# A change to a kernel

A Trainium2 kernel in Tile. Each change is traced through the code before it is run; then its result is given, and at the end why.

## The inputs

From the reference program:

~~~python
D_MODEL = 1024
BATCH = 1
SEQ = 512
DEPTH = 2
GRID_W = 64
CTX_LEN = 256
HEAD_DIM = 64
A_HEADS = (D_MODEL // HEAD_DIM) // 2
A_KV_HEADS = 2
A_WIDTH = A_HEADS * HEAD_DIM
B_HEADS = (D_MODEL // HEAD_DIM) // 2
B_WIDTH = B_HEADS * HEAD_DIM
DECAY_LORA = 64
ICLR_LORA = 64
GATE_LORA = 128
C_HEADS = D_MODEL // HEAD_DIM
C_KV_HEADS = 4
C_WIDTH = C_HEADS * HEAD_DIM
WINDOW = 128
Q_BLOCK = 128
D_FF = 2816
N_MOD = 9
ROPE_THETA = 10000.0
EPS = 1e-6
GN_EPS = 64e-5
NEG_BIG = -1e30
A_COLS = A_WIDTH + 2 * A_KV_HEADS * HEAD_DIM
A_SPLITS = (A_WIDTH, A_WIDTH + A_KV_HEADS * HEAD_DIM)
RWKV_COLS = 3 * B_WIDTH + 2 * DECAY_LORA + 2 * ICLR_LORA + GATE_LORA
RWKV_SPLITS = (B_WIDTH, 2 * B_WIDTH, 3 * B_WIDTH, 3 * B_WIDTH + 2 * DECAY_LORA,
               3 * B_WIDTH + 2 * DECAY_LORA + 2 * ICLR_LORA)
EVEN_COLS = A_COLS + RWKV_COLS
ODD_COLS = C_WIDTH + 2 * C_KV_HEADS * HEAD_DIM
ODD_SPLITS = (C_WIDTH, C_WIDTH + C_KV_HEADS * HEAD_DIM)
def setup_inputs(seed: int = 0) -> dict:
    key = jax.random.key(seed)
    ks = iter(jax.random.split(key, 32))
    nrm = lambda shape, s: s * jax.random.normal(next(ks), shape, jnp.float32)
    uni = lambda shape, lo, hi: jax.random.uniform(next(ks), shape, jnp.float32, lo, hi)
    n_even = (DEPTH + 1) // 2
    n_odd = DEPTH // 2
    D = D_MODEL
    return {
        "x": nrm((BATCH, SEQ, D), 1.0),
        "c": nrm((BATCH, D), 1.0),
        "ctx": nrm((BATCH, CTX_LEN, D), 1.0),
        "c_ctx": nrm((D,), 1.0),
        "w_mod": nrm((DEPTH, D, N_MOD * D), 0.5 * D ** -0.5),
        "b_mod": nrm((DEPTH, N_MOD * D), 0.02),
        "ffn_in": nrm((DEPTH, 2, D, 2 * D_FF), D ** -0.5),
        "ffn_out": nrm((DEPTH, 2, D_FF, D), D_FF ** -0.5),
        "even_w_in": nrm((n_even, D, EVEN_COLS), D ** -0.5),
        "even_w_out": nrm((n_even, A_WIDTH + B_WIDTH, D), (A_WIDTH + B_WIDTH) ** -0.5),
        "q_gain": 1.0 + nrm((n_even, HEAD_DIM), 0.05),
        "k_gain": 1.0 + nrm((n_even, HEAD_DIM), 0.05),
        "rwkv_mu": uni((n_even, 2, RWKV_COLS), 0.0, 0.5),
        "rwkv_w0": uni((n_even, 2, B_WIDTH), -4.0, 1.0),
        "rwkv_w2": nrm((n_even, 2, DECAY_LORA, B_WIDTH), 0.1),
        "rwkv_a0": nrm((n_even, 2, B_WIDTH), 0.5),
        "rwkv_a2": nrm((n_even, 2, ICLR_LORA, B_WIDTH), 0.1),
        "rwkv_g2": nrm((n_even, GATE_LORA, B_WIDTH), GATE_LORA ** -0.5),
        "rwkv_k_k": 0.85 + nrm((n_even, B_WIDTH), 0.05),
        "rwkv_k_a": 1.0 + nrm((n_even, B_WIDTH), 0.05),
        "rwkv_r_k": nrm((n_even, B_HEADS, HEAD_DIM), 0.1),
        "rwkv_gn_w": 1.0 + nrm((n_even, B_WIDTH), 0.05),
        "rwkv_gn_b": nrm((n_even, B_WIDTH), 0.02),
        "odd_w_in": nrm((n_odd, D, ODD_COLS), D ** -0.5),
        "odd_w_out": nrm((n_odd, C_WIDTH, D), C_WIDTH ** -0.5),
        "sink": nrm((n_odd, C_HEADS), 1.0),
        "final_gain": 1.0 + nrm((D,), 0.05),
    }
def setup_inputs(seed=0):
    import zlib
    import numpy as np
    out = dict(_drawn_inputs(seed))
    spreads = {}
    factors = {'q_gain': 8.0,
     'k_gain': 8.0,
     'rwkv_w2': 4.328,
     'rwkv_k_k': 6.825,
     'rwkv_k_a': 5.184,
     'rwkv_gn_w': 8.0,
     'rwkv_gn_b': 32.859,
     'sink': 8.0}
    for name, (base, spread) in spreads.items():
        noise = np.random.default_rng([zlib.crc32(name.encode()), seed]).standard_normal(out[name].shape)
        drawn = base * np.exp(spread * noise) if base else spread * noise
        out[name] = __import__('jax').numpy.asarray(drawn.astype(out[name].dtype))
    for name, factor in factors.items():
        out[name] = (out[name] * factor).astype(out[name].dtype)
    return out
~~~

## The kernel

This version passes the check below. Parts that the changes do not touch are left out, as marked.

~~~python
import itertools
import math
from contextlib import ExitStack, nullcontext
from types import SimpleNamespace
import numpy as np
import concourse.bass as bass
import concourse.tile as tile
from concourse import mybir
F32 = mybir.dt.float32
F32R = mybir.dt.float32r
I32 = mybir.dt.int32
AF = mybir.ActivationFunctionType
# ... lines 13 to 16 left out
P = 128
D = 1024
KD = 8
NL = 512
NC = 256
# ... lines 22 to 25 left out
NEG = -1e30
# ... lines 27 to 43 left out
        self.name, self.T = name, T
        self.done = set()
        self.h, self.g = "h" + name, "pL" if name == "L" else "gC"
    def use(self, wp, tp, banks, acc=None, lock=False):
        self.wp, self.tp, self.banks, self.acc, self.lock = wp, tp, itertools.cycle(banks), acc, lock
class Kernel:
    def __init__(self, tc, aps, stop=None):
        self.tc, self.nc, self.aps, self.stop = tc, tc.nc, aps, stop
        self.L, self.C = Stream("L", NL), Stream("C", NC)
        self.tasks, self.spare, self.parts, self.queue = [], [], None, []
        self.open = self.pause = False
        self.free, self.jobs, self.early, self.due = [], [], [], None
# ... lines 56 to 58 left out
    def t(self, pool, shape, tag, dtype=F32, **kw):
        return pool.tile(shape, dtype, tag=tag, name=tag, **kw)
    def small(self, tag, bufs, pool=None):
        return self.t(pool or self.tp, [P, 256], tag, bufs=bufs)
    def bank(self, tag="d"):
        n = 512 * self.sbanks if tag == "s" else 512
        return self.ps.tile([P, n], F32, tag=tag, name=tag, bufs=self.banks[tag])[:, :512]
# ... lines 66 to 72 left out
    def pair(self, s, tag, dtype=F32R):
        if tag == "hC":
            if not self.spare:
                x = self.t(self.ap, [P, 2, 2, s.T], tag, dtype)
                self.spare = [(x[:, i, 0], x[:, i, 1]) for i in (1, 0)]
            return self.spare.pop()
        x = self.t(self.ap, [P, 2, s.T], tag, dtype)
        return x[:, 0], x[:, 1]
    def split(self, src, hi, lo, eng=None):
        self.nc.scalar.activation(hi, src, AF.Copy)
        (eng or self.nc.vector).tensor_tensor(lo, src, hi.bitcast(F32), op=ALU.subtract)
    def weights(self, src, n, s):
        nc, pool = self.nc, s.wp
        out = []
        for c in range(0, n, 512):
            w = min(512, n - c)
            if self.early:
                raw = self.early.pop(0)
            else:
                raw = self.t(pool, [P, 512], "raw", bufs=4 if pool is self.wp else 3)
                nc.sync.dma_start(raw[:, :w], src[:, c : c + w])
            hi = self.t(pool, [P, 512], "whi", F32R, bufs=3)
            lo = self.t(pool, [P, 512], "wlo", F32R, bufs=3)
            self.split(raw[:, :w], hi[:, :w], lo[:, :w])
            out += [(hi[:, i : i + P], lo[:, i : i + P]) for i in range(0, w, P)]
        return out
    def mm3(self, out, w, mh, ml, first, last):
        mm = self.nc.tensor.matmul
        mm(out, w[0], mh, start=first, stop=False)
        mm(out, w[0], ml, start=False, stop=False)
        mm(out, w[1], mh, start=False, stop=last)
    def go(self, gen):
        try:
            while True:
                next(gen)
        except StopIteration as e:
            return e.value
    def spawn(self, gen):
        self.parts.append([0.5, self.clock, gen])
    def later(self, gen):
        if self.parts is None:
            self.go(gen)
        else:
            self.queue.append(gen)
# ... lines 117 to 123 left out
    def rest(self):
        if self.pause:
            yield "rest"
    def merge(self, *gens, keep=None):
        gens += (keep,) if keep else ()
        self.parts, self.clock = [[rank, 0.0, gen] for rank, gen in enumerate(gens)], 0.0
        owed = 0.0
        with self.tc.manual_schedule(engines={mybir.EngineType.PE}):
            while self.parts:
                self.pause = keep is not None and len(self.parts) == 1
                ready = [p for p in self.parts if p[1] <= self.clock]
                if not ready:
                    self.clock = min(p[1] for p in self.parts)
                    continue
                p = min(ready, key=lambda p: p[0])
                if keep is not None and owed > 0:
                    p = next((q for q in ready if q[2] is keep), p)
                try:
                    with self.tc.high_priority(self.urgent[p[2]]) if p[2] in self.urgent else nullcontext():
                        step = next(p[2])
                except StopIteration:
                    self.parts.remove(p)
                    continue
                if step == "rest":
                    if len(self.parts) == 1:
                        break
                elif step is None:
                    p[1] = self.clock + 0.2
                else:
                    self.clock += step[0]
                    owed = min(owed + self.share * step[0], 2) - (step[0] if p[2] is keep else 0)
                    p[1] = self.clock + step[1] * 1.32
        self.parts, self.pause = None, False
# ... lines 157 to 160 left out
    def background(self, n):
        self.credit = min(self.credit + n, 5)
        for _ in range(min(int(self.credit), len(self.tasks) + 1) if self.started else 0):
            self.credit -= 1
            rest, self.due = self.due, self.tasks.pop(0)() if self.tasks else None
            if rest:
                rest()
    def load(self, pool, name, shape):
        x = self.t(pool, shape, name)
        self.nc.scalar.dma_start(x, self.aps[name])
        return x
    def constants(self):
        nc, cp = self.nc, self.cp
        self.par = par = self.load(cp, "par", [P, NPAR + 1])
        self.ident = self.load(cp, "ident", [P, P])
# ... lines 176 to 178 left out
        for i, v in enumerate((EPS, GN_EPS, -0.5)):
            nc.vector.memset(self.cols[:, i : i + 1 if i < 2 else 6], v)
        self.eps, self.gneps, self.mhalf = self.cols[:, 0:1], self.cols[:, 1:2], self.cols[:, 2:6]
        self.bones = self.load(cp, "bones", [P, P])
        self.ident2 = self.t(cp, [P, 64], "ident2")
        for q in (slice(0, 64), slice(64, 128)):
# ... lines 185 to 190 left out
        nc.vector.tensor_tensor(self.mu, par[:, C_MU0 : C_MU0 + 15], par[:, C_MU1 : C_MU1 + 15], op=ALU.add)
        ts(self.mu, self.mu, -1.0, 1.0, op0=ALU.mult, op1=ALU.add)
        self.half = self.t(cp, [P, 16], "half")
        ts(self.half, par[:, C_W0 : C_W0 + 16], 0.5, None, op0=ALU.mult)
        self.ka1 = self.t(cp, [P, 4], "ka1")
        ts(self.ka1, par[:, C_KA : C_KA + 4], -1.0, 1.0, op0=ALU.mult, op1=ALU.add)
        self.mods = {(l, s): self.t(cp, [P, 9, KD], f"mod{l}{s.name}") for l in (0, 1) for s in (self.L, self.C)}
    def silu2(self, x, th):
        self.nc.scalar.activation(th, x, AF.Tanh, scale=0.5)
        self.nc.vector.scalar_tensor_tensor(x, th, 1.0, x, op0=ALU.add, op1=ALU.mult)
    def mod_load(self, l, n, tag):
# ... lines 202 to 235 stand in the diff
            if v and l == 1 and i >= 5:
                continue
            out = self.mods[l, s][:, i, ns]
            e = v and eng or nc.vector
            sl = slice(8 * i + ns.start, 8 * i + ns.stop)
            e.tensor_tensor(out, self.modacc[:, l, v, sl], self.bmod[:, l, sl], op=ALU.add)
            if i % 3 == 1:
                e.tensor_scalar(out, out, 1.0, None, op0=ALU.add)
            elif i in (2, 8):
# ... lines 245 to 252 stand in the diff
            out += [lambda i=i, n=n, m=m: task(i, n, m) for n in range(8 * i, 8 * i + 8, m)]
        return out
    def rstd(self, sums, n, scale, eps, thread="d"):
        r = self.t(self.tp, [P, 4], "r" + thread, bufs=2)[:, :n]
        self.nc.scalar.activation(r, sums, AF.Identity, scale=scale, bias=eps)
        self.nc.gpsimd.tensor_tensor(r, r, self.mhalf[:, :n], op=ALU.pow)
        return r
    def spread(self, out, r):
        m = out.shape[0]
        for a in range(out.shape[1] // P):
            self.nc.tensor.matmul(out[:, a * P : (a + 1) * P], r[a].to_broadcast([P, m]), self.ident, start=True, stop=True)
    def square(self, s, d, eng):
        if d == 0:
            s.sq = [s.acc()]
            x = s.sq[0]
        else:
            x = self.t(s.tp, [P, 512], "sq", bufs=2 if s.tp is self.tp else 1)[:, : s.T]
        self.nc.scalar.activation(x, s.X[d], AF.Square)
        if d == KD - 1:
            s.sq.append(x)
        elif d:
            eng.tensor_tensor(s.sq[0], s.sq[0], x, op=ALU.add)
    def rms(self, s):
        nc, nt = self.nc, s.T // P
        tag = None
        if s.lock:
            ps, tag = yield from self.scores()
            sums, out = ps[:, 512 : 512 + nt], ps[:, : s.T]
        else:
            sums = self.bank_of(s)[:, :nt]
            out = self.bank_of(s)[:, : s.T]
        for a in range(nt):
            for i, x in enumerate(s.sq):
                nc.tensor.matmul(sums[:, a : a + 1], x[:, a * P : (a + 1) * P], self.ones, start=i == 0, stop=i == 1)
        r = self.rstd(sums, nt, 1.0 / D, self.eps, s.name)
        yield 0.43 * nt, 1.5
        self.spread(out, [r[:, a : a + 1] for a in range(nt)])
        yield 0.22 * nt, 0.4
        return out, tag
    def head_rms(self, ps, sq, scale, eps, thread, wide=None):
        nc = self.nc
        for a in (0, 1):
            nc.tensor.matmul(ps[:, 256 + 2 * a : 258 + 2 * a], sq[:, a * P : (a + 1) * P], self.bones[:, 0:P:64], start=True, stop=True)
        r = self.rstd(ps[:, 256:260], 4, scale, eps, thread)
# ... lines 297 to 301 left out
        else:
            nc.scalar.activation(wide.rearrange("p (a c) -> p a c", c=64), r.unsqueeze(2).to_broadcast([P, 4, 64]), AF.Copy)
# ... lines 304 to 308 left out
    def modulate(self, s, l, i, k, r, out):
        nc, m = self.nc, self.mods[l, s]
        shift, scale = m[:, i, k : k + 1], m[:, i + 1, k : k + 1]
        if k % 2 == 0:
            s.x = self.pair(s, s.g, F32)
        x = s.x[k % 2]
        nc.vector.scalar_tensor_tensor(x, s.X[k], scale, r, op0=ALU.mult, op1=ALU.mult)
        nc.scalar.activation(out[0], x, AF.Identity, bias=shift)
        nc.vector.scalar_tensor_tensor(out[1], x, shift, out[0].bitcast(F32), op0=ALU.add, op1=ALU.subtract)
    def norm_mod(self, s, l, i):
        out = [self.pair(s, s.h) for _ in range(KD)]
        yield 0, 1.7
        r, tag = yield from self.rms(s)
        for k in range(KD):
            self.modulate(s, l, i, k, r, out[k])
            yield 0, s.T / 450
        if tag:
            self.free.append(tag)
        yield 0, 1
        return out
    def ffn(self, l, f, streams, hs=None, bg=(0, 0), into=None):
        nc, aps = self.nc, self.aps
        i0 = 0 if f == 0 else 6
        start = hs is not None
        if hs is None:
            hs = {}
            for s in streams:
                hs[s] = yield from self.norm_mod(s, l, i0)
        win, wout = aps["ffn_in"][l, f], aps["ffn_out"][l, f]
        alone = len(streams) == 1
        ws = streams[0]
        for m0, part in PARTS:
            G = {s: [] for s in streams}
            for mi in range(part):
                pt = {}
                for s in streams:
                    if s is self.L:
                        pt[s] = (self.bank_of(s), self.bank_of(s))
                    else:
# ... lines 348 to 370 stand in the diff
                    nc.scalar.activation(a, pg, AF.Tanh, scale=0.5)
                    nc.vector.scalar_tensor_tensor(a, a, 1.0, pg, op0=ALU.add, op1=ALU.mult)
                    nc.vector.tensor_tensor(a, a, pu, op=ALU.mult)
                    G[s].append(self.pair(s, s.g))
                    self.split(a, *G[s][mi])
                if alone:
                    yield from self.rest()
            last = m0 + part == NM
            for ss in [(s,) for s in streams[::-1]] if last else [streams]:
                X = {s: s.X for s in ss}
                if last and into and self.L in ss:
                    self.L.X = yield from into()
                for d in range(KD):
                    w = self.weights(wout[d][:, m0 * P : (m0 + part) * P], part * P, ws)
                    for s in ss:
                        po = self.bank_of(s)[:, : s.T]
                        for mi in range(part):
                            self.mm3(po, w[mi], *G[s][mi], mi == 0, mi == part - 1)
                        yield s.T * part / 800, 0
                        gate = self.mods[l, s][:, i0 + 2, d : d + 1]
                        nc.vector.scalar_tensor_tensor(s.X[d], po, gate, X[s][d], op0=ALU.mult, op1=ALU.add)
                        if last:
                            self.square(s, d, nc.gpsimd)
                    self.background(bg[1])
                    if alone:
                        yield from self.rest()
                if last:
                    ss[0].done.add((l, f))
    def project(self, src, hs, s, use, wait=False):
        w = self.weights(src, 1024, s)
        pt = self.bank_of(s)[:, : s.T]
        for k in range(KD):
            self.mm3(pt, w[k], *hs[k], k == 0, k == KD - 1)
            if k % 2 and k < KD - 1:
# ... lines 405 to 407 left out
        post = use(pt)
# ... lines 409 to 411 left out
        yield from self.rest()
    def project2(self, jobs, hs, s):
        pts = [self.bank_of(s)[:, : s.T] for _ in jobs]
        for k0 in (0, 4):
            for (src, _), pt in zip(jobs, pts):
                w = self.weights(src[:, k0 * P :], 512, s)
                for k in range(k0, k0 + 4):
                    self.mm3(pt, w[k - k0], *hs[k], k == 0, k == KD - 1)
                    if k % 2:
                        yield s.T / 400, 0
        for (_, use), pt in zip(jobs, pts):
            post = use(pt)
# ... lines 424 to 426 left out
        yield from self.rest()
    def w_out(self, src, os, s, l, part=slice(0, KD)):
        n = part.stop - part.start
        for d in range(KD):
            w = self.weights(src[d][:, part.start * P : part.stop * P], n * P, s)
            pt = self.bank_of(s)[:, : s.T]
            for k in range(n):
                self.mm3(pt, w[k], *os[part.start + k], k == 0, k == n - 1)
# ... lines 435 to 437 left out
            self.nc.vector.scalar_tensor_tensor(s.X[d], pt, gate, s.X[d], op0=ALU.mult, op1=ALU.add)
            if part.stop == KD:
                self.square(s, d, self.nc.gpsimd)
            yield from self.rest()
    def block_sum(self, x, thread):
        ps = self.bank(thread)[:, :256]
        self.nc.tensor.matmul(ps, self.bones, x, start=True, stop=True)
        return ps
    def rotate(self, x, off):
        nc = self.nc
        sw = self.small("sw", 2)
        sl = slice(off, off + 256)
# ... lines 450 to 453 left out
    def keys(self, x, row, kh, kl):
        nc = self.nc
        src = x[row : row + 64]
        nc.scalar.activation(kh[0:64], src, AF.Copy)
        nc.scalar.activation(kh[64:128], src, AF.Copy)
        hb = kh[row : row + 64].bitcast(F32)
        nc.vector.tensor_tensor(kl[0:64], src, hb, op=ALU.subtract)
        nc.vector.tensor_tensor(kl[64:128], src, hb, op=ALU.subtract)
    def queries(self, x):
        out = []
        for half, r, o in ((0, 0, 64), (1, 64, 0)):
            q = self.t(self.rp, [P, 256], f"q{half}", F32R, bufs=self.qbufs)
            self.nc.scalar.activation(q[r : r + 64], x[r : r + 64], AF.Copy)
            self.nc.vector.tensor_tensor(q[o : o + 64], x[r : r + 64], q[r : r + 64].bitcast(F32), op=ALU.subtract)
            out.append(q)
        return out
    def tokens(self, pt, out):
        nc = self.nc
        xs = []
        for off in range(0, pt.shape[1], 256):
            xs.append(self.small("x", 4))
            nc.scalar.activation(xs[-1], pt[:, off : off + 256], AF.Copy)
        return self.tokens2(xs, out)
    def tokens2(self, xs, out):
        nc = self.nc
        yield 0, 1
        if self.banks.get("o"):
            ps, tag = self.bank("o"), None
# ... lines 482 to 489 left out
        if tag:
            self.free.append(tag)
# ... lines 492 to 512 left out
    def a_prepare(self, s, pt, gain, ys, use=None):
# ... lines 514 to 532 left out
    def a_heads(self, q, kv, keys, V, dst):
# ... lines 534 to 537 left out
        for h in (0, 1):
            n = 0
            for kh, kl in keys:
                T = kh.shape[1]
# ... lines 542 to 555 left out
        nc, T = self.nc, s.T
        mu0, mu1 = (self.par[:, b + c : b + c + 1] for b in (C_MU0, C_MU1))
        nc.scalar.activation(f, pt, AF.Copy, scale=self.mu[:, c : c + 1])
        nc.vector.scalar_tensor_tensor(f[:, 1:], pt[:, : T - 1], mu0, f[:, 1:], op0=ALU.mult, op1=ALU.add)
        nc.vector.scalar_tensor_tensor(f[:, : T - 1], pt[:, 1:], mu1, f[:, : T - 1], op0=ALU.mult, op1=ALU.add)
    def rwkv_keys(self, u, off):
# ... lines 562 to 564 left out
        sq = self.small("xg", 1)
# ... lines 566 to 569 left out
    def rwkv_prepare(self, u):
# ... lines 571 to 605 left out
        act(tw, tw, AF.Exp, scale=0.5 * DECAY)
# ... lines 607 to 618 left out
        u.A = A = u.tile()
        gt(b24(A[:, :, 0]), two4(u.nkk), prv, op=ALU.mult)
        gt(b24(A[:, :, 1]), two4(u.r), cur, op=ALU.mult)
        for e, q, _ in HALVES:
# ... lines 623 to 627 left out
    def rwkv_inverse(self, u):
        nc, BK, A, t0 = self.nc, u.BK, u.A, u.t0
        tt, mm, act = nc.vector.tensor_tensor, nc.tensor.matmul, nc.scalar.activation
        PL = u.tile().rearrange("p (z b) a t -> p z (b a t)", z=2)
        PT, LV = b8(PL[:, 0]), PL[:, 1]
        u.PT, u.LV = PT, b8(LV)
        act(PT, self.ident2.unsqueeze(1).to_broadcast([P, 8, 64]), AF.Copy)
        u.X = X = (u.tile(), u.tile())
# ... lines 636 to 647 left out
        T = b8(self.wide("ta"))
# ... lines 649 to 653 left out
        ps = self.bank("g")
        same = t0[0] == t0[1]
# ... lines 656 to 707 left out
    def rwkv_blocks(self, u, S, Sout):
        nc, rp, W, A, X, PT, UV, tok = self.nc, self.rp, u.W, u.A, u.X, u.PT, u.UV, u.tok
# ... lines 710 to 763 left out
    def rwkv_read(self, j, g2, y, r, k, v, sg, out):
# ... lines 765 to 769 left out
        sq = self.small("xy", 2)
        nc.scalar.activation(sq, y, AF.Square)
        yield 0.4, 1.2
        ps = self.bank("c")
        rms = self.head_rms(ps, sq, 1.0 / 64, self.gneps, "g")
# ... lines 775 to 785 left out
    def even_features(self, s, hs):
        nc, win = self.nc, self.aps["even_in"]
# ... lines 788 to 804 left out
    def even_qkv(self, s, hs):
        nc, win = self.nc, self.aps["even_in"]
# ... lines 807 to 816 left out
        def last():
            yield from self.project(win[3], hs, s, queries(3), wait=True)
            self.later(self.mark(s, "qkv"))
        return [
            self.project(win[4], hs, s, lambda pt: self.a_prepare(
                s, pt, self.par[:, C_KG : C_KG + 1], [self.small("x", 4) for _ in offs], keys), wait=True),
            self.project(win[5], hs, s, lambda pt: self.tokens(pt, self.V[:, t0 : t0 + s.T // P]), wait=True),
            *(self.project(win[i], hs, s, queries(i), wait=True) for i in range(3)),
# ... lines 825 to 830 left out
        while not all(name in s.done for s, name in conds):
            yield None
    def even_attend(self, s):
        tiles = range(6) if s is self.L else range(4, 6)
# ... lines 835 to 926 left out
    def odd_keys(self, s, hs):
        nc, win = self.nc, self.aps["odd_in"]
        s.K = {}
        def place():
            if s is self.C:
                return self.pair(s, "aC")
            x = self.t(self.ap, [P, 2, 2, NC], "hC", F32R)
            return [x[:, z].rearrange("p a t -> p (a t)") for z in (0, 1)]
        def keys(c):
            def use(pt):
                for kv in (0, 1):
                    s.K[2 * c + kv] = place()
                for off in range(0, s.T, 256):
                    x = self.small("x", 4)
                    nc.scalar.activation(x, pt[:, off : off + 256], AF.Copy)
# ... lines 942 to 946 left out
        jobs = [(win[8 + c], keys(c)) for c in (0, 1)]
        jobs += [(win[10 + c], lambda pt, c=c: self.tokens(pt, s.V[:, c])) for c in (0, 1)]
        yield from self.project2(jobs[:2], hs, s)
        yield from self.project2(jobs[2:], hs, s)
    def odd_queries(self, hs):
        nc, win, L = self.nc, self.aps["odd_in"], self.L
        L.o = []
        def heads(i):
            def use(pt):
                L.o.append(self.pair(L, "pL"))
                x = flat(self.t(self.ap, [P, 2, NC], "gC"))
                xs = [x[:, off : off + 256] for off in (0, 256)]
                nc.scalar.activation(x, pt, AF.Copy)
# ... lines 960 to 963 left out
        def rows(i, xs):
            for h, x in enumerate(xs):
# ... lines 966 to 972 left out
                for n in (0, 1):
                    sl = slice(256 * h + P * n, 256 * h + P * n + P)
                    job = i, 2 * h + n, [z[:, n * P : n * P + P] for z in q], [z[:, sl] for z in L.o[i]]
                    pairs.append(SimpleNamespace(job=job, pT=[None, None], st=None))
                order = ((0, 0), (1, 0), (1, 1), (0, 1)) if h else ((0, 0), (0, 1), (1, 0), (1, 1))
                self.jobs += [SimpleNamespace(pair=pairs[n], h=h) for n, h in order]
        for i in range(8):
            yield from self.project(win[i], hs, L, heads(i))
        self.later(self.mark(L, "queries"))
    def odd_attend(self):
        scored, turned = [], []
        while True:
# ... lines 985 to 987 left out
            if len(scored) > 1 or scored and not new:
                u = scored.pop(0)
                yield from self.c_turn(u)
                turned.append(u)
            if new:
                yield from self.c_scores(new)
                scored.append(new)
            if len(turned) > 1 or turned and not new:
                u = turned.pop(0)
                if u.h:
                    yield from self.c_values(u.pair)
            if not (self.jobs or scored or turned) and "queries" in self.L.done:
                return
    def c_scores(self, u):
        nc = self.nc
        i, qt, q, _ = u.pair.job
# ... lines 1004 to 1009 left out
        tiles = u.pair.tiles = [4, 5, 2, 3] if zeros else [*range(t0, t1 + 1), 4, 5]
        n = u.n = len(tiles) * P
        mask = self.win[:, (4, 3, 2, 0)[qt] * P :][:, :n]
        tag = "s" if n <= 512 else "s2"
        u.sc = self.ps.tile([P, 512 if n <= 512 else 1024], F32, tag=tag, name=tag, bufs=self.banks[tag])
        if u.pair.st is None:
            u.pair.st = self.t(self.rp, [P, 5, 2], "st", bufs=4)
        m, b, r, e, z = (u.pair.st[:, c, h : h + 1] for c in range(5))
        o = 0
        for k, src, w in keys:
            while w:
                x = min(w, 512 - o % 512)
                for y in (0, 1):
                    nc.tensor.matmul(u.sc[:, o : o + x], q[h], k[y][:, src : src + x], start=y == 0, stop=y == 1)
                o, src, w = o + x, src + x, w - x
        sc = u.sc[:, :n]
        stt = nc.vector.scalar_tensor_tensor
        nc.vector.tensor_tensor_reduce(sc, sc, mask, 1.0, NEG, op0=ALU.add, op1=ALU.max, accum_out=m)
        stt(b, m, -0.125, self.nsink[:, int(zeros), head : head + 1], op0=ALU.mult, op1=ALU.min)
        u.pr = self.t(self.rp, [P, self.width], "pr", bufs=4)
        nc.scalar.activation(u.pr[:, :n], sc, AF.Exp, scale=0.125, bias=b, accum_out=r)
# ... lines 1031 to 1035 left out
    def c_turn(self, u):
        p = u.pair
        p.pT[u.h] = self.turned(u.sc[:, : u.n], u.pr, u.n // P, u.h)
        yield u.n / 1200, 0
    def c_values(self, p):
        nc = self.nc
        i, qt = p.job[:2]
        c, o = i // 4, (i // 2 % 2) * 64
        r, e, z = (p.st[:, x] for x in (2, 3, 4))
        if qt == 3:
            nc.vector.scalar_tensor_tensor(e, z, self.par[:, NPAR : NPAR + 1], e, op0=ALU.mult, op1=ALU.add)
        nc.vector.tensor_tensor(r, r, e, op=ALU.add)
        nc.vector.reciprocal(r, r)
        y = self.t(self.rp, [P, P], "y", bufs=2)
        v = [(self.L.V[:, c, t] if t < 4 else self.C.V[:, c, t - 4])[:, o : o + 64] for t in p.tiles]
        self.values(self.bank("o"), p.pT, v, (r[:, 0:1], r[:, 1:2]), y)
# ... lines 1052 to 1108 stand in the diff
        L, C, go = self.L, self.C, self.go
        with ExitStack() as ctx:
            def pool(n, **k):
                return tc.tile_pool(name=n, reuse_waits="tile", **k)
            enter = ctx.enter_context
            self.cp, self.wp, self.tp = (enter(pool(n, bufs=1)) for n in ("cp", "wp", "tp"))
            self.ap = enter(tc.tile_pool(name="ap", bufs=8))
            dp = enter(tc.tile_pool(name="dp", bufs=1, space=DRAM))
            spill = {s: dp.tile([P, KD, s.T], F32, name="spill" + s.name) for s in (L, C)}
            def put(s, n):
                for k in range(KD):
                    nc.sync.dma_start(aps[n][k * P : (k + 1) * P], s.X[k])
# ... lines 1121 to 1123 left out
            def move(s, src=None, dst=None, engs=(nc.sync,), n=None):
                c = KD // len(s.tiles)
                n = n or c
                for i in range(0, KD, n):
                    x = s.tiles[i // c][:, i % c : i % c + n]
                    eng = engs[i // n % len(engs)]
                    if src is not None:
                        eng.dma_start(x, src[:, i : i + n])
                    else:
                        eng.dma_start(dst[:, i : i + n], x)
            T = self.t
            self.t = lambda p, shape, tag, dtype=F32, **kw: T(p, shape, tag, dtype, **(
                dict(bufs=AP_BUFS[tag]) if p is self.ap else kw))
            tile_C = lambda: [self.t(self.ap, [P, 4, NC], "xC") for _ in (0, 1)]
            self.pbufs, self.qbufs, self.sbanks, self.width = 1, 1, 2, 768
            with pool("ps", bufs=1, space=PSUM) as self.ps, pool("fp", bufs=1) as self.fp:
                self.banks = dict(d=5, g=3)
                acc = {s: lambda s=s: flat(self.t(self.ap, [P, 2, NC], "aC"))[:, : s.T] for s in (L, C)}
# ... lines 1142 to 1158 stand in the diff
                def into():
                    self.background(999)
                    return place(L, [self.t(self.ap, [P, 2, NL], "qL") for _ in range(4)])
                    yield
                def norm_C():
                    yield from self.wait((C, (0, 0)))
# ... lines 1165 to 1171 stand in the diff
            psm = enter(ExitStack())
            self.ps, self.banks, self.free = psm.enter_context(pool("psm", bufs=1, space=PSUM)), dict(d=2, g=2, c=1, y=1), ["s"]
            C.use(self.wp, self.tp, "d", acc[C])
            L.use(self.wp, self.tp, "d", lock=True)
            with pool("rp", bufs=1) as self.rp:
                rp = self.rp
                self.rope = self.load(rp, "rope", [P, 2, NL])
                self.gmask = self.load(rp, "gmask", [P, 2, P])
                self.reset = self.load(rp, "reset", [P, 256])
                self.pmask = self.t(rp, [P, 2, 6, 64], "pm8", mybir.dt.uint8)
                for d in (0, 1):
                    pm = self.t(self.wp, [P, 512], "raw", bufs=4)[:, :384]
                    nc.scalar.dma_start(pm, aps["pmask"][:, d].rearrange("p l t -> p (l t)"))
# ... lines 1185 to 1189 left out
                def norm_L():
                    L.hs = yield from self.norm_mod(L, 0, 3)
                    L.done.add("norm")
# ... lines 1193 to 1197 left out
                def dense():
                    self.share = 0.42
                    for x in self.even_features(C, C.hs):
                        yield from x
                    yield from self.wait((L, "norm"))
                    for x in self.even_qkv(C, C.hs):
                        yield from x
                    C.done.add("read")
                    qkv = self.even_qkv(L, L.hs)
                    yield from qkv.pop(0)
                    yield from self.wait((C, "unit0"))
                    for n, x in enumerate(self.even_features(L, L.hs)):
# ... lines 1210 to 1216 left out
                    C.X = place(C, tile_C())
                    move(C, src=spill[C])
# ... lines 1219 to 1221 left out
                    yield from self.ffn(0, 1, (C,))
                    yield from self.ffn(1, 0, (C,))
                    C.hs = yield from self.norm_mod(C, 1, 3)
                    self.prefer(rest, 1)
# ... lines 1226 to 1229 left out
                    self.prefer(rest, 1)
                    yield from self.odd_keys(C, C.hs)
# ... lines 1232 to 1234 left out
                rest = dense()
# ... lines 1236 to 1238 left out
                self.merge(norm_L(), chain, self.queued(), heads, keep=rest)
# ... lines 1240 to 1242 left out
            with pool("fp2", bufs=1) as self.fp:
                acc = lambda: self.t(self.fp, [P, NL], "acc")
                L.use(self.fp, self.fp, "gcgy", acc, lock=True)
                def into():
                    self.prefer(rest, -1)
                    return place(L, [self.t(self.ap, [P, 2, NL], "qL") for _ in range(4)])
                    yield
                def latents():
                    L.X = place(L, [self.t(self.fp, [P, KD, NL], "XL")])
                    move(L, src=spill[L], n=4)
# ... lines 1253 to 1255 left out
                    yield from self.ffn(0, 1, (L,))
                    if stop == "c":
                        return
                    yield from self.ffn(1, 0, (L,), into=into)
                    L.hs = yield from self.norm_mod(L, 1, 3)
                self.merge(latents(), rest)
# ... lines 1262 to 1265 left out
            with pool("ps3", bufs=1, space=PSUM) as self.ps, pool("rp1", bufs=1) as self.rp:
                self.banks, self.sbanks = dict(d=2, o=1, s=3, s2=1), 1
                L.use(self.wp, self.tp, "dsss")
                self.rope = self.load(self.rp, "rope", [P, 2, NL])
                self.win = self.load(self.rp, "win", [P, 7 * P])
                L.V = self.t(self.rp, [P, 2, 4, P], "V")
                def dense():
                    yield from self.odd_keys(L, L.hs)
                    L.use(self.wp, self.tp, "d")
                    yield from self.odd_queries(L.hs)
                    self.open = False
                def out():
                    while self.outs < 16 or self.open:
                        yield None
                    yield from self.w_out(aps["odd_out"], L.o, L, 1, slice(0, 4))
                self.open = True
                self.ahead = self.outs = 0
                self.merge(self.odd_attend(), self.queued(), dense(), out())
                if stop == "mix1":
                    for i in range(8):
                        for z in (0, 1):
                            nc.sync.dma_start(aps["oL"][z, i], L.o[i][z].bitcast(F32))
                    return
            with pool("ps4", bufs=1, space=PSUM) as self.ps, pool("fp3", bufs=1) as self.fp:
                self.banks = dict(d=8)
                L.use(self.wp, self.tp, "d", acc)
                go(self.w_out(aps["odd_out"], L.o, L, 1, slice(4, 8)))
                go(self.ffn(1, 1, (L,)))
                r, _ = go(self.rms(L))
                for k in range(KD):
                    x = L.X[k]
                    nc.vector.scalar_tensor_tensor(x, x, self.par[:, C_FG + k : C_FG + k + 1], r, op0=ALU.mult, op1=ALU.mult)
                    nc.sync.dma_start(aps["out"][k * P : (k + 1) * P], x)
AP_BUFS = dict(hL=8, pL=8, xC=2, hC=4, gC=8, aC=4, qL=4)
def host_constants():
# ... lines 1301 to 1312 left out
    for d in (0, 1):
        for lv, m in enumerate((1, 2, 4, 8, 16, 32)):
# ... lines 1315 to 1319 left out
    zero = np.zeros((P, 2 * P))
    win = np.concatenate([zero, np.where(k >= q, 0.0, NEG), zero[:, :P], np.where(k <= q, 0.0, NEG), zero], 1)
    reset = np.ones((P, 256))
    reset[:, ::64] = 0.0
    bones = np.kron(np.eye(2), np.ones((64, 64)))
    c = dict(rope=rope, gmask=gm, pmask=pm, win=win, reset=reset, bones=bones,
             ident=np.eye(P))
    return {k: np.ascontiguousarray(v, dtype=f) for k, v in c.items()}
def layout(I):
    A = {k: np.asarray(v) for k, v in I.items()}
# ... lines 1330 to 1336 stand in the diff
    o["ffn_in"] = A["ffn_in"].reshape(2, 2, KD, P, 2, NM, P).transpose(0, 1, 5, 3, 4, 2, 6).reshape(2, 2, NM, P, 2048)
    o["ffn_out"] = A["ffn_out"].reshape(2, 2, NM, P, KD, P).transpose(0, 1, 4, 3, 2, 5).reshape(2, 2, KD, P, NM * P)
    chunk = lambda w: w.reshape(KD, P, w.shape[1] // P, P).transpose(2, 1, 0, 3).reshape(w.shape[1] // P, P, D)
    o["even_in"], o["odd_in"] = chunk(A["even_w_in"][0]), chunk(A["odd_w_in"][0])
    o["even_out"], o["odd_out"] = chunk(A["even_w_out"][0]), chunk(A["odd_w_out"][0])
    o["lora"] = np.stack([A["rwkv_w2"][0].reshape(P, 4, P), A["rwkv_a2"][0].reshape(P, 4, P),
                          A["rwkv_g2"][0].reshape(P, 4, P)], 2).transpose(1, 0, 2, 3)
    col = lambda v: v.reshape(-1, P).T
    par = [np.tile(A["q_gain"][0], 2)[:, None], np.tile(A["k_gain"][0], 2)[:, None],
           col(A["rwkv_mu"][0, 0]), col(A["rwkv_mu"][0, 1]), col(A["rwkv_w0"][0].reshape(-1)), col(A["rwkv_a0"][0].reshape(-1)),
           col(A["rwkv_k_k"][0]), col(A["rwkv_k_a"][0]), col(A["rwkv_r_k"][0].reshape(-1)), col(A["rwkv_gn_w"][0]),
           col(A["rwkv_gn_b"][0]), np.broadcast_to(A["sink"][0][None], (P, 16)), col(A["final_gain"]),
# ... lines 1349 to 1351 left out
def kernel(**inputs):
# ... lines 1353 to 1356 left out
    aps = {n: nc.dram_tensor(n, a.shape, mybir.dt.from_np(a.dtype), kind="ExternalInput").ap() for n, a in arrays.items()}
    aps["out"] = nc.dram_tensor("out", (D, NL), F32, kind="ExternalOutput").ap()
    with tile.TileContext(nc) as tc:
        Kernel(tc, aps).run()
    r = run_bass_kernel_spmd(nc, [arrays], core_ids=[0])
    return np.ascontiguousarray(np.asarray(r.results[0]["out"]).T)[None]
~~~

## The check

Each version is built for the chip and then run in the instruction-level simulator with its race detector on. The run must end, and the outputs must be finite and agree with the reference within bounds. A version can fail by a data race, a semaphore race, a deadlock, NaN or inf, wrong values, a read of memory that it has not written, or a refusal by the build. The simulator fills memory that was never written with NaN and refuses most reads of bytes that still belong to an earlier tile. Tile gives a tile its slot at its first write; tiles of one tag take their slots in the order in which the code first writes them, while other ready work may be reordered; a deadlock over slots is found when the kernel is built. The race detector takes semaphore waits and drains, with what follows from them, as order. Queue order serves between TensorE's matmuls and transposes, except in the row-tile case below; on another engine it does not order a compute instruction's write after an earlier compute instruction's read, whatever the distance. It also counts as data races, when nothing orders them, two engines on one PSUM bank and 32-partition quadrant, reads included; two matmuls from different row tiles of one tiling mode into one bank and quadrant; and two Pool instructions in which different Q7 cores both read or both write the same 16 partitions, the cores being counted from each operand's start partition. A wait on an engine's compute instruction covers its earlier compute instructions. Most reads of SBUF or PSUM bytes last written under another tensor's name are refused, padding included.

## Change 1, to the kernel above

~~~diff
--- before.py
+++ after.py
@@ -202,34 +202,28 @@
         w = self.t(self.ap, [P, D], tag)
         self.nc.sync.dma_start(w, self.aps["wmod"][l, n])
         return w
-    def mod_chunk(self, l, n, w=None, pool=False):
-        nc = self.nc
-        if w is None:
-            w = self.mod_load(l, n, "qL")
-        bf = mybir.dt.bfloat16
+    def mod_chunk(self, l, n):
+        nc, w = self.nc, self.mod_load(l, n, "qL")
         for v in (0, 1):
-            out = self.modacc[:, l, v, n : n + 1]
             if v and l == 1 and n >= 40:
                 break
-            if v and pool:
-                prod = self.t(self.fp, [P, D], "prod", bufs=2)
-                nc.gpsimd.tensor_tensor(prod, w, self.cb[:, 1], op=ALU.mult)
-                return lambda: nc.scalar.activation(self.t(self.fp, [P, D], "junk2", bf), prod, AF.Copy, scale=0.5, accum_out=out)
-            nc.vector.scalar_tensor_tensor(self.t(self.fp, [P, D], "junk", bf), w, 0.5, self.cb[:, v], op0=ALU.mult, op1=ALU.mult,
-                                           accum_out=out)
-        return lambda: None
-    def mod_half(self, h, ws):
+            nc.vector.scalar_tensor_tensor(self.t(self.fp, [P, D], "junk", mybir.dt.bfloat16), w, 0.5, self.cb[:, v], op0=ALU.mult, op1=ALU.mult,
+                                           accum_out=self.modacc[:, l, v, n : n + 1])
+    def mod_quarter(self, q, ws, ps):
         nc = self.nc
-        ps = self.bank("g")
         for k, w in enumerate(ws):
             nc.tensor.matmul(ps[:2], self.cc[:, k], w, start=k == 0, stop=k == KD - 1)
         row = self.t(self.tp, [P, 512], "sq", bufs=2)[:2]
         nc.scalar.activation(row, ps[:2], AF.Copy, scale=0.5)
-        yield 7, 0.6
+        yield 3.4, 0.6
         for n in range(4):
             nc.tensor.transpose(ps[:, 2 * n : 2 * n + 2], row[:, n * P : (n + 1) * P], self.ident[:2, :2])
-        nc.vector.tensor_copy(self.modacc[:, 0, :, 4 * h : 4 * h + 4], ps[:, :8].rearrange("p (n v) -> p v n", v=2))
-        yield 0.5, 0
+        ks = slice(2 * q, 2 * q + 2)
+        acc = self.modacc[:, 0, :, : 2 * KD].rearrange("p v (i k) -> p v i k", i=2)[:, :, :, ks]
+        nc.vector.tensor_copy(acc, ps[:, :8].rearrange("p (i n v) -> p v i n", i=2, v=2))
+        for i in (0, 1):
+            self.mod_done(0, i, ks, nc.gpsimd if i else None)
+        yield 0.5, 0.4
     def mod_done(self, l, i, ns=slice(0, KD), eng=None):
         nc = self.nc
         for v, s in ((0, self.L), (1, self.C)):
@@ -245,8 +239,9 @@
                 e.tensor_scalar(out, out, 0.25, None, op0=ALU.mult)
     def mod_tasks(self, l, idx):
         def task(i, n, m):
-            rest = [self.mod_chunk(l, x) for x in range(n, n + m)]
-            return lambda: ([x() for x in rest], self.mod_done(l, i) if (n + m) % 8 == 0 else None)
+            for x in range(n, n + m):
+                self.mod_chunk(l, x)
+            return lambda: self.mod_done(l, i) if (n + m) % 8 == 0 else None
         out = []
         for i in idx:
             m = 2 if l == 1 and i >= 5 else 1
@@ -348,23 +343,27 @@
                         b = self.bank_of(s)
                         pt[s] = (b[:, :256], b[:, 256:])
                 w = {}
+                step = 2 if alone or start and not m0 + mi else 4
                 if streams == (self.L,):
-                    order = [(g, k, streams) for k, g in itertools.product((0, 4), (0, 1))]
-                elif start and not m0 + mi:
-                    order = [(0, 0, streams), (1, 0, streams[:1]), (0, 4, streams), (1, 0, streams[1:]), (1, 4, streams)]
+                    order = [(g, k, k + 4, streams) for k, g in itertools.product((0, 4), (0, 1))]
+                elif step == 2 and not alone:
+                    a, b = streams[:1], streams[1:]
+                    order = [(0, 0, 2, a), (1, 0, 2, a), (0, 2, 4, a), (1, 2, 4, a), (0, 0, 4, b),
+                             (0, 4, 6, a), (1, 4, 6, a), (0, 6, 8, a), (1, 6, 8, a), (0, 4, 8, b), (1, 0, 8, b)]
                 else:
-                    order = [(g, k, streams) for g, k in itertools.product((0, 1), (0, 4))]
-                for g, k0, ss in order:
-                    if ss[0] is ws:
-                        w[g, k0] = self.weights(win[m0 + mi][:, g * 1024 + k0 * P :], 512, ws)
-                    for k in range(k0, k0 + 4):
+                    order = [(g, k, k + 4, streams) for g, k in itertools.product((0, 1), (0, 4))]
+                for g, k0, k1, ss in order:
+                    for k in range(k0, k1):
+                        k4 = k // 4 * 4
+                        if (g, k4) not in w:
+                            w[g, k4] = self.weights(win[m0 + mi][:, g * 1024 + k4 * P :], 512, ws)
                         for s in ss:
                             while len(hs[s]) <= k:
                                 yield None
-                            self.mm3(pt[s][g], w[g, k0][k % 4], *hs[s][k], k == 0, k == KD - 1)
-                        if k % 4 == 3 or k % 2 and alone:
-                            self.background(bg[0])
-                            yield sum(s.T for s in ss) / 400 * (1 if alone else 2), 0
+                            self.mm3(pt[s][g], w[g, k4][k % 4], *hs[s][k], k == 0, k == KD - 1)
+                        if k % step == step - 1:
+                            self.background(bg[0] * step / 4)
+                            yield sum(s.T for s in ss) * step / 800, 0
                 for s in streams:
                     pg, pu = pt[s]
                     a = self.t(self.fp, [P, NL], "fL", bufs=1 if s.lock else 2) if s is self.L else self.small("x", 4)
@@ -1052,57 +1051,57 @@
         self.split(y, *p.job[3])
         self.outs += 1
         yield len(v) / 4, 0
-    def start(self, hs):
-        src, first, dma = self.aps["wmod0"], self.aps["ffn_in"][0, 0, 0], self.nc.sync.dma_start
-        ws = [self.mod_load(0, 8 + n, "pL") for n in range(4)]
-        w0 = []
-        for i in range(4):
-            x = self.t(self.ap, [P, 2, 512], "qL")
-            dma(x, src[:, 2 * i : 2 * i + 2, :512])
-            w0 += [x[:, 0], x[:, 1]]
-        for c in (0, 1024):
+    def start(self, hs, load_C):
+        L, C, nc = self.L, self.C, self.nc
+        src, first, dma = self.aps["wmod0"], self.aps["ffn_in"][0, 0, 0], nc.sync.dma_start
+        ap, fp, ws = self.ap, self.fp, [[] for _ in range(4)]
+        def squares(s):
+            sq = [x for _ in range(KD // 2) for x in self.pair(s, s.h, F32)]
+            for d in range(KD):
+                nc.scalar.activation(sq[d], s.X[d], AF.Square)
+                if 0 < d < KD - 1:
+                    nc.vector.tensor_tensor(sq[0], sq[0], sq[d], op=ALU.add)
+            s.sq = [sq[0], sq[-1]]
+        def load(q, homes):
+            for i, (pool, tag, n) in enumerate(homes):
+                x = self.t(pool, [P, D], tag, bufs=n).rearrange("p (k n) -> p k n", k=2)
+                dma(x, src[q, :, 2 * i : 2 * i + 2])
+                ws[q] += [x[:, 0], x[:, 1]]
+        def weights(c):
             self.early.append(self.t(self.wp, [P, 512], "raw", bufs=4))
             dma(self.early[-1], first[:, c : c + 512])
-        ws += [self.mod_load(0, 8 + n, "pL") for n in range(4, KD)]
-        for k in range(KD):
-            x = self.t(self.ap, [P, 512], "gC")
-            dma(x, src[:, k, 512:])
-            w0.append(x)
-        both = self.L, self.C
-        for s in both:
-            sq = [x for _ in range(KD // 2) for x in self.pair(s, s.h, F32)]
-            for d in range(KD):
-                self.nc.scalar.activation(sq[d], s.X[d], AF.Square)
-                if 0 < d < KD - 1:
-                    self.nc.vector.tensor_tensor(sq[0], sq[0], sq[d], op=ALU.add)
-            s.sq = [sq[0], sq[-1]]
-        norms, rs = [self.rms(s) for s in both], {}
-        yield next(norms[0])
-        due = []
-        for n, w in enumerate(ws):
-            due.append(self.mod_chunk(0, 8 + n, w, True))
-            if n:
-                due[n - 1]()
-        halves = [self.mod_half(h, w0[8 * h : 8 * h + 8]) for h in (0, 1)]
-        yield next(halves[0])
-        yield next(norms[1])
-        for h in (0, 1):
-            yield from halves[h]
-            if h:
-                due[-1]()
-            for i in (0, 1):
-                self.mod_done(0, i, slice(4 * h, 4 * h + 4), self.nc.gpsimd if i else None)
-            if not h:
-                for s, norm in zip(both, norms):
-                    rs[s], _ = yield from norm
-            for n in range(4 * h, 4 * h + 4):
-                for s in both:
-                    out = self.pair(s, s.h)
-                    self.modulate(s, 0, 0, n, rs[s], out)
-                    hs[s].append(out)
-            if not h:
-                next(halves[1])
-                yield 7, 1
+        squares(L)
+        load(0, [(ap, "qL", 4)] * 4)
+        weights(0)
+        weights(1024)
+        load_C()
+        load(1, [(ap, "pL", 8)] * 4)
+        weights(512)
+        weights(1536)
+        squares(C)
+        load(2, [(ap, "hC", 4)] * 2 + [(fp, "prod", 2)] * 2)
+        load(3, [(ap, "hL", 8)] * 4)
+        dma(self.cb, self.aps["cb"])
+        ps, rs = self.bank("d"), {}
+        quarters = [self.mod_quarter(q, ws[q], ps) for q in range(4)]
+        yield from quarters[0]
+        rs[L], _ = yield from self.rms(L)
+        def normed(s, q):
+            for n in (2 * q, 2 * q + 1):
+                out = self.pair(s, s.h)
+                self.modulate(s, 0, 0, n, rs[s], out)
+                hs[s].append(out)
+        for q in range(4):
+            normed(L, q)
+            yield 0, 2.2
+            if q < 3:
+                yield from quarters[q + 1]
+            if not q:
+                rs[C], _ = yield from self.rms(C)
+            normed(C, q)
+            yield 0, 0
+        for v in (0, 1):
+            self.silu2(self.cb[:, v], self.t(fp, [P, D], "prod", bufs=2))
         self.started = True
     def run(self):
         nc, tc, aps, stop = self.nc, self.tc, self.aps, self.stop
@@ -1142,17 +1141,14 @@
                 L.use(self.wp, self.tp, "d", acc[L])
                 C.use(self.wp, self.tp, "g", acc[C])
                 self.cb = self.t(self.fp, [P, 2, D], "cb")
-                nc.scalar.dma_start(self.cb, aps["cb"])
                 self.cc = self.load(self.cp, "cc", [P, KD, 2])
                 L.X = place(L, [self.t(self.fp, [P, KD, NL], "XL")])
                 C.X = place(C, tile_C())
-                for s, n, c in ((L, "xT", 2), (C, "cT", 4)):
-                    move(s, src=aps[n].rearrange("(k p) t -> p k t", p=P), n=c)
+                chunks = lambda n: aps[n].rearrange("(k p) t -> p k t", p=P)
+                move(L, src=chunks("xT"), n=2)
                 self.constants()
                 self.bmod = self.load(self.fp, "bmod", [P, 2, 72])
                 self.modacc = self.t(self.fp, [P, 2, 2, 72], "modacc")
-                for v in (0, 1):
-                    self.silu2(self.cb[:, v], self.t(self.fp, [P, D], "prod", bufs=2))
                 self.silu2(flat(self.cc), self.t(self.cp, [P, 2 * KD], "th"))
                 self.tasks = self.mod_tasks(0, range(2, 9)) + self.mod_tasks(1, range(9))
                 hs = {L: [], C: []}
@@ -1165,7 +1161,7 @@
                     if stop != "f1":
                         move(C, dst=spill[C])
                         C.hs = yield from self.norm_mod(C, 0, 3)
-                self.merge(self.start(hs), norm_C(), self.ffn(0, 0, (L, C), hs=hs, bg=(0.8, 1.6), into=into))
+                self.merge(self.start(hs, lambda: move(C, src=chunks("cT"), n=4)), norm_C(), self.ffn(0, 0, (L, C), hs=hs, bg=(0.8, 1.6), into=into))
                 if stop == "f1":
                     return put(L, "dL"), put(C, "dC")
                 move(L, dst=spill[L])
@@ -1330,7 +1326,7 @@
     o = host_constants()
     o["xT"], o["cT"] = A["x"][0].T, A["ctx"][0].T
     o["cc"] = np.stack([A["c"][0], A["c_ctx"]]).reshape(2, KD, P).transpose(2, 1, 0)
-    o["wmod0"] = A["w_mod"][0][:, :D].reshape(KD, P, D).transpose(1, 0, 2)
+    o["wmod0"] = A["w_mod"][0][:, : 2 * D].reshape(KD, P, 2, 4, 256).transpose(3, 1, 0, 2, 4).reshape(4, P, KD, 512)
     o["cb"] = np.broadcast_to(np.stack([A["c"][0], A["c_ctx"]])[None], (P, 2, D))
     o["wmod"] = A["w_mod"].reshape(2, D, 72, P).transpose(0, 2, 3, 1)
     o["bmod"] = A["b_mod"].reshape(2, 72, P).transpose(2, 0, 1)
~~~

### Trace

**Step 1. Hunks in order.**
- `mod_chunk`: drops its argument `w` and the Pool variant; uses one `qL` tile and Vector sums into `modacc`.
- `mod_half` becomes `mod_quarter`: one shared PSUM tile `ps`, 8 matmuls, 4 transposes, a copy into `modacc`, and `mod_done` for i=0,1.
- `mod_tasks`: the `rest` list goes.
- `ffn`: the order tuples gain `k1`, with `step` 2 or 4; weights are fetched lazily per `(g, k4)`.
- `start`: new homes for the `wmod0` data in tags `qL`, `pL`, `hC`, `prod` and `hL`; squares stay in `hL`/`hC`; `cb` is loaded late on sync; a new interleave.
- `run`: the early `cb` load and its silu go, and C's load moves into `start`.
- `layout`: `wmod0` becomes [4, P, KD, 512].

**Step 2. Do layout and `mod_quarter` indices agree?** The host reshape is `(KD, P, 2, 4, 256)`, transposed by (3,1,0,2,4). Column c of quarter q is therefore i*256 + c', model chunk k = 2q + c'//128. The transposes put block n at `ps[:, 2*n : 2*n + 2]`, with n = 2i + n' and v last. The copy reads "(i n v) -> p v i n" and writes `modacc` columns 8i + 2q + n', which are the columns `mod_done` reads through `8 * i + ns.start`. For q=0 these are columns 0,1 and 8,9; for q=3, 6,7 and 14,15. The values agree, and both sides are [P,2,2,2] fp32.

**Step 3. Are matmul operands legal?** `self.cc[:, k]` is [P,2] and `w` is [P,512], so the output `ps[:2]` is 512 fp32, one bank. Transposes follow the Scalar read of the same tile, and Tile orders accesses to one tile. No rule is broken here.

**Step 4. PSUM tiles.** Tag `d` has 5: one for `ps`, two for L's `pt`, two for `rms(L)`. Tag `g` has 3: one for C's `pt`, two for `rms(C)`. Both fit without waiting on anything later.

**Step 5. Early weights.** `self.early` is filled with columns 0, 1024, 512, 1536. The new ffn order first asks for (0,0), (1,0), (0,4), (1,4), which is the same order. `whi` and `wlo` have 3 slots. The fourth set, (1,4), is made at `(1, 4, 6, a)`, after `(0, 0, 4, b)` has finished with (0,0). It closes.

**Step 6. Late `cb` and moved C loads.** `dma(self.cb, ...)` precedes `silu2` on it, and background tasks run only after `self.started = True`, the line following. `C.X` is loaded by `load_C()` before `squares(C)`. `prod` holds two tiles of `ws[2]`, read by quarter 2 before the silu reuses the tag.

**Step 7. Slots of `hC`, bufs 4.** `squares(C)` takes four pairs, two per tile, hence 2 tiles; `load(2, ...)` takes 2 more. `normed(C, 0)` and `normed(C, 1)` take the squares' slots. `normed(C, 2)` needs a slot of `ws[2]`, whose matmuls are in quarter 2, traced during trip q=1. That is earlier, so it closes.

**Step 8. Slots of `hL`, bufs 8.** `squares(L)` calls `self.pair(s, s.h, F32)` 4 times: tiles 0-3. `load(3, [(ap, "hL", 8)] * 4)` takes tiles 4-7. The tag is full.
- q=0: `normed(L, 0)` writes tiles 8 and 9, after `rms(L)` has released the squares.
- q=1: `normed(L, 1)` writes tiles 10 and 11. Squares' slots are used up.
- q=2: `normed(L, 2)` writes tiles 12 and 13. Live at that point are 8-11, which ffn reads for every `mi`, and 4-7, the data of `ws[3]`. A slot comes only when quarter 3's first matmuls have read tile 4.

Quarter 3 is traced by `yield from quarters[q + 1]` at q=2, after `normed(L, 2)` and after `yield 0, 2.2`. That by itself need not lock, since the matmuls of quarter 3 do not use tile 12 and other engines' work may be reordered. The question is whether any TensorE instruction that reads tile 12 is traced before quarter 3, because `manual_schedule(engines={mybir.EngineType.PE})` keeps the TensorE order as traced.

**Step 9. Run `merge` around that yield.** `start` has rank 0 and ffn rank 2; a step's second number delays its generator by 1.32 times.
- After `normed(L, 0)`: the window is 2.2*1.32 = 2.9. ffn runs `(0, 0, 2, a)` and `(1, 0, 2, a)`, each 512*2/800 = 1.28, total 2.56. Then `len(hs[L])` is 2, so k=2 polls.
- Quarter 1, `rms(C)`, `normed(C, 0)` follow. `yield 0, 0` leaves `start` ready and first by rank, so `normed(L, 1)` comes at once; `hs[L]` has 4.
- In the second window ffn runs `(0, 2, 4, a)` and `(1, 2, 4, a)` to 2.56, still under 2.9. Then it runs the first half of `(0, 0, 4, b)`, 0.64, to 3.2. `hs[C]` has 2, so k=2 polls.
- Quarter 2, then `normed(C, 1)`, then at once `normed(L, 2)`: `hs[L]` has 6 and `hs[C]` has 4.
- In the third window ffn runs C's k=2,3, to 0.64. The clock is below 2.9, so `start` is not ready. ffn goes on to `(0, 4, 6, a)`: the guard `while len(hs[s]) <= k` passes for k=4, and `mm3` with `hs[L][4]` is traced. `hs[L][4]` lives in tile 12.

Only after that does `start` return and trace quarter 3's matmuls.

**Step 10. The cycle.** The `mm3` on `hs[L][4]` waits for `modulate` to write tile 12. That write waits for a slot of `hL`. The slot waits for a matmul of quarter 3 on `ws[3]`. That matmul stands behind the `mm3` on TensorE. The only slack would be a ninth `hL` slot, and `AP_BUFS` says `hL=8`. Could the window be skipped? Even if polls shift the clock by 0.2, the third window needs just 0.64 out of 2.9 before the tile-12 read is traced, so the margin is wide.

**Step 11. Remaining places.** The `pL` homes hold 4 of 8, read in quarter 1. The `qL` tiles are read in quarter 0. `background(bg[0] * step / 4)` runs no task until `started`. Nothing else comes earlier.

**Step 12. Forecast.** Values, bank counts and other tags close. The `hL` homes of quarter 3, together with the fixed TensorE order, make a cycle that does not depend on run-time timing, so the build should find a deadlock over slots. The remaining doubt is how the left-out builder treats manual order, which is only named in the printed line.

Verdict before the run: it deadlocks (chance of passing: 8 in 100).

### Result

The version deadlocked.

~~~text
DeadlockException: Deadlock detected!
Tile whi_558 (needed by I-560, InstActivation from kernel.py::82) is waiting for a slot of tag 'whi' (without tag= or offset=, a tile's tag is its name) of pool 'wp' (bufs=3); all of that tag's slots are held by whi_262, whi_383, whi_393.
Tile raw_715 (needed by I-716, InstDMACopy from kernel.py::93) is waiting for a slot of tag 'raw' (without tag= or offset=, a tile's tag is its name) of pool 'wp' (bufs=4); all of that tag's slots are held by raw_556, raw_592, raw_628, raw_658.
Tile hL_368 (needed by I-371, InstActivation from kernel.py::311) is waiting for a slot of tag 'hL' (without tag= or offset=, a tile's tag is its name) of pool 'ap' (bufs=8); all of that tag's slots are held by hL_192, hL_194, hL_196, hL_198, hL_247, hL_252, hL_312, hL_317.
If the tiles on a line above must be live at the same time, raise bufs= for their tag or give some of them another tag.
  line 1355, in kernel: with tile.TileContext(nc) as tc:
~~~

## Trying a fix

Step 10 found this cycle: `hL_368` is its tile 12, and `hL_192` to `hL_198` hold quarter 3's data; the `whi` and `raw` lines follow from it. A repair must have the `hL` data read earlier, so quarters 1 and 3 exchange homes without another slot.

~~~diff
--- before.py
+++ after.py
@@ -1076,10 +1076,10 @@
         weights(1024)
         load_C()
-        load(1, [(ap, "pL", 8)] * 4)
+        load(1, [(ap, "hL", 8)] * 4)
         weights(512)
         weights(1536)
         squares(C)
         load(2, [(ap, "hC", 4)] * 2 + [(fp, "prod", 2)] * 2)
-        load(3, [(ap, "hL", 8)] * 4)
+        load(3, [(ap, "pL", 8)] * 4)
         dma(self.cb, self.aps["cb"])
         ps, rs = self.bank("d"), {}
~~~

Quarter 1 is traced before `normed(L, 1)`, so its four `hL` slots serve `normed(L, 2)` and `normed(L, 3)` without a later matmul. In `pL`, four data tiles and four `s.x` tiles make exactly eight; the first `G` tile comes after quarter 3. Tile sizes and space stay equal. The remaining risk is a fault the deadlock hid, in the late `cb` load or the shared `ps`, neither of which shows one on reading. Chance of passing: 80 in 100.

The patched version passed the check.

The run bears out that exchanging the homes breaks the cycle; it was not run on a chip. The patch cures the fault and gives up no part of the change. "A repair must have the `hL` data read earlier" is too strong: ten `hL` slots would also break this cycle, if space allowed. Another place to mend is the loop, by tracing quarter 3 before `normed(L, 2)`. Neither of these was run.

## Why change 1 failed

A slot is freed only when its tile's readers have run, so under a fixed TensorE order those of its readers that are matmuls have to stand before the first matmul that needs the slot's next tile. The code's `manual_schedule` and the build's message agree with this rule. Before the change `hL` held no `wmod0` data: four slots of squares and four free ones served all eight modulated L pairs.

On a chip. The build stops while the instructions are being ordered, so no program exists and nothing reaches a chip.

The trace in hindsight. Steps 8 to 10 decided it, and the recounted windows hold: 2.904 against 0.64 in the third. One detail is false. Step 10: "The only slack would be a ninth `hL` slot". `normed(L, 2)` makes two pairs, and `(0, 4, 6, a)` reads `hs[L][4]` and `hs[L][5]` before its yield, so ten slots would be needed; this was not run. The result settles the doubt in step 12: the build reports the cycle. Nor are more slots the only way out: the patched version passed with `hL=8` unchanged.

To carry over. When staged input data borrows slots of a tag whose later tiles feed another interleaved generator, check that the matmuls that free those slots are traced before the first matmul that reads a later tile which has to take one of those slots, since TensorE order is fixed here. Later tiles that find other slots are not bound by this: `normed(L, 0)` takes slots of the squares, and its matmuls may stand before quarter 1.
